# A change to a kernel

A Trainium2 kernel in raw Bass. Each change is traced through the code before it is run; then its result is given, and at the end why.

## The inputs

From the reference program:

~~~python
D_MODEL = 1024
BATCH = 1
SEQ = 512
DEPTH = 1
CHUNK = 64
HEAD_DIM = 64
Q_BLOCK = 128
A_HEADS = 4
A_QK = A_HEADS * 2 * HEAD_DIM
A_WIDTH = A_HEADS * 2 * HEAD_DIM
B_HEADS = 8
B_KV_HEADS = 2
B_WINDOW_CHUNKS = 2
B_WIDTH = B_HEADS * HEAD_DIM
B_KV = B_KV_HEADS * HEAD_DIM
C_HEADS = 8
C_LEFT_CHUNKS = 8
C_WIDTH = C_HEADS * HEAD_DIM
C_MAX_REL = 256
C_REL_SIZE = C_MAX_REL + CHUNK
T5_BUCKETS = 32
T5_MAX_DIST = 128
D_FF = 2816
CONV_W = 3
N_BRANCHES = 3
EPS = 1e-6
NEG_INF = -1e30
IN_SIZES = [A_QK, A_QK, A_WIDTH, B_WIDTH, B_KV, B_KV, C_WIDTH, C_WIDTH, C_WIDTH]
IN_COLS = sum(IN_SIZES)
SPLIT_POINTS = [int(v) for v in np.cumsum(IN_SIZES)[:-1]]
kernel_name = "hybrid_gated_streaming_encoder"
_drawn_inputs = setup_inputs
def setup_inputs(seed: int = 0) -> dict:
    key = jax.random.key(seed)
    ks = jax.random.split(key, 24)
    def nrm(k, shape, scale):
        return jax.random.normal(k, shape, jnp.float32) * scale
    return {
        'x': nrm(ks[0], (BATCH, SEQ, D_MODEL), 1.0),
        'w_in': nrm(ks[1], (DEPTH, D_MODEL, IN_COLS), D_MODEL ** -0.5),
        'lambda_q1': nrm(ks[2], (DEPTH, HEAD_DIM), 0.1),
        'lambda_k1': nrm(ks[3], (DEPTH, HEAD_DIM), 0.1),
        'lambda_q2': nrm(ks[4], (DEPTH, HEAD_DIM), 0.1),
        'lambda_k2': nrm(ks[5], (DEPTH, HEAD_DIM), 0.1),
        'subln_g': 1.0 + nrm(ks[6], (DEPTH, 2 * HEAD_DIM), 0.02),
        't5_table': nrm(ks[7], (T5_BUCKETS, A_HEADS + B_HEADS), 0.5),
        'sinks': nrm(ks[8], (DEPTH, B_HEADS), 0.5),
        'c_rel_table': nrm(ks[9], (DEPTH, C_REL_SIZE, C_HEADS), 0.5),
        'w_proj_a': nrm(ks[10], (DEPTH, A_WIDTH, D_MODEL), A_WIDTH ** -0.5),
        'w_proj_b': nrm(ks[11], (DEPTH, B_WIDTH, D_MODEL), B_WIDTH ** -0.5),
        'w_proj_c': nrm(ks[12], (DEPTH, C_WIDTH, D_MODEL), C_WIDTH ** -0.5),
        'w_gate': nrm(ks[13], (DEPTH, D_MODEL, N_BRANCHES * D_MODEL), D_MODEL ** -0.5),
        'b_gate': nrm(ks[14], (DEPTH, N_BRANCHES * D_MODEL), 0.1),
        'w_out': nrm(ks[15], (DEPTH, D_MODEL, D_MODEL), D_MODEL ** -0.5),
        'g_pre_mix': 1.0 + nrm(ks[16], (DEPTH, D_MODEL), 0.02),
        'g_post_mix': 1.0 + nrm(ks[17], (DEPTH, D_MODEL), 0.02),
        'g_pre_ffn': 1.0 + nrm(ks[18], (DEPTH, D_MODEL), 0.02),
        'g_post_ffn': 1.0 + nrm(ks[19], (DEPTH, D_MODEL), 0.02),
        'w_ffn_up': nrm(ks[20], (DEPTH, D_MODEL, 2 * D_FF), D_MODEL ** -0.5),
        'conv_w': nrm(ks[21], (DEPTH, CONV_W, 2 * D_FF), CONV_W ** -0.5),
        'conv_b': nrm(ks[22], (DEPTH, 2 * D_FF), 0.02),
        'w_ffn_down': nrm(ks[23], (DEPTH, D_FF, D_MODEL), D_FF ** -0.5),
    }
def setup_inputs(seed=0):
    import zlib
    import numpy as np
    out = dict(_drawn_inputs(seed))
    spreads = {}
    factors = {'subln_g': 3.289,
     'sinks': 64.0,
     'g_post_mix': 3.477,
     'g_pre_ffn': 3.493,
     'g_post_ffn': 17.39,
     'conv_b': 3.564}
    for name, (base, spread) in spreads.items():
        noise = np.random.default_rng([zlib.crc32(name.encode()), seed]).standard_normal(out[name].shape)
        drawn = base * np.exp(spread * noise) if base else spread * noise
        out[name] = __import__('jax').numpy.asarray(drawn.astype(out[name].dtype))
    for name, factor in factors.items():
        out[name] = (out[name] * factor).astype(out[name].dtype)
    return out
~~~

## The kernel

This version passes the check below. Parts that the changes do not touch are left out, as marked.

~~~python
import concourse.bass as bass
from concourse import mybir
from contextlib import ExitStack
ALU = mybir.AluOpType
ACT = mybir.ActivationFunctionType
F32 = mybir.dt.float32
F32R = mybir.dt.float32r
P = 128
SEQ, D = 512, 1024
CHUNK = 64
KT = D // P
TT = SEQ // P
FF = 2816
FT = FF // P
# ... lines 15 to 17 left out
RING = 4
# ... lines 19 to 28 left out
QA, KA, VA, QB, KB, VB, QC, KC, VC = 0, 512, 1024, 1536, 2048, 2176, 2304, 2816, 3328
Y_HI, Y_LO = 0, UNITS
QK_PG, V_PG, PT_PG, K_LAST_PG = 24, 34, 38, 42
Q_LO_PG = Y_HI + 10
MIX_HI, MIX_LO = 24, 32
PLAIN = 2
# ... lines 35 to 40 stand in the diff
LAST_PAIR_AT = 6
DOWN_SLOTS = (2, 3, 0)
DOWN_ORDER = (0, 2, 3, 1)
BY_TILE, BY_PRODUCT = 3, 2
N_PAGES = 2 * FT
SC_BANK, PT_BANK, O_BANK, G_BANK = 0, 2, 4, 6
P_PAGE, YTOK_PAGE, BIAS_PAGE = 0, 2, 4
SINK_OUT = 256
T_ATT = 3 * 9 + 3 * 3 + 2
T_MIX = 4 * KT
T_OUT = KT
T_UP = 2 * FT
B_MIX = T_ATT
B_OUT = B_MIX + T_MIX
B_UP = B_OUT + T_OUT
B_DOWN = B_UP + T_UP
# ... lines 57 to 111 left out
def build_encoder(nc, x, w_in, lambda_q1, lambda_k1, lambda_q2, lambda_k2, subln_g, t5_table, sinks,
# ... lines 113 to 126 left out
    with ExitStack() as ctx:
        def sb(name, shape, dtype=F32):
            return ctx.enter_context(nc.sbuf_tensor(name, shape, dtype))
        def sem(name):
            return ctx.enter_context(nc.semaphore(name))
        raw = sb("ring_raw", [P, RING, 1024])
        whi = sb("ring_hi", [P, RING, 1024], F32R)
        wlo = sb("ring_lo", [P, RING, 1024], F32R)
        u_hi = sb("u_hi", [P, KT, SEQ], F32R)
        u_lo = sb("u_lo", [P, KT, SEQ], F32R)
        pages = sb("pages", [P, N_PAGES, 512], F32R)
        scratch = sb("scratch", [P, 8, 512])
        wide = sb("wide", [P, 8, 512])
        v_feat = sb("v_feat", [P, SEQ])
        ident = sb("ident", [P, P])
        cols = sb("cols", [P, 4 * 44 + 24])
# ... lines 143 to 164 left out
        psum = ctx.enter_context(nc.psum_tensor("banks", [P, 8, 512], F32))
# ... lines 166 to 196 left out
        first_tokens, mixed_sums = wide[:, 0, :], wide[:, 1, :]
        second_raw = wide[:, 2:4, :].rearrange("p h n -> p (h n)")[:, 0:768]
# ... lines 199 to 211 left out
        def down_part(n, part):
            hi, lo = down_buffer(n)
            return hi[:, 512 * part:512 * part + 512], lo[:, 512 * part:512 * part + 512]
        def down_raw(n):
            row = raw[:, DOWN_SLOTS[n % 3], :]
# ... lines 217 to 258 left out
        def raw_quarter(row, col):
            return raw[:, SLOT[row], 512 * col:512 * col + 512]
        def weight_quarter(row, col):
            c = slice(512 * col, 512 * col + 512)
            return whi[:, SLOT[row], c], wlo[:, SLOT[row], c]
        def weight_form(q):
            if q == 1:
                return whi[:, SLOT[1], 0:512], wlo[:, SLOT[1], 0:512], wide[:, 1, :]
            if q == 2:
                return whi[:, SLOT[3], 512:1024], wlo[:, SLOT[3], 512:1024], wide[:, 0, :]
            pg = W_FORM_PG + 2 * (q - 3)
            return pages[:, pg, :], pages[:, pg + 1, :], raw_quarter(1, 0) if q == 3 else raw[:, SLOT[3], 512:1024]
        def u_quarter(row, col, ks):
            k, c = slice(4 * row + ks.start, 4 * row + ks.stop), slice(256 * col, 256 * col + 256)
            return u_hi[:, k, c], u_lo[:, k, c]
        def u_form(q, ks):
            if q == 4:
                return u_quarter(0, 1, ks)
            pg = U_FORM_PG[q - 1]
            c = ks.start // 2
            if ks.stop - ks.start == 2:
                return [pages[:, pg[i], :].rearrange("p (k n) -> p k n", k=2) for i in (c, 2 + c)]
            return [pages[:, pg[i], 256 * (ks.start % 2):256 * (ks.start % 2) + 256].unsqueeze(1) for i in (c, 2 + c)]
        def u_raw(q, c):
            pg = ((3, 4, 7, 5), (0, 1, 6, 2))[c][q]
# ... lines 284 to 289 stand in the diff
        small_loaded = [sem(f"small_loaded{i}") for i in range(9)]
        raw_loaded = [sem(f"raw_loaded{r}") for r in range(RING)]
        bias_loaded = [sem(f"bias_loaded{r}") for r in range(4)]
        dist_stored = sem("dist_stored")
        h_loaded = sem("h_loaded")
        gains_loaded = sem("gains_loaded")
        gain_ffn_loaded = sem("gain_ffn_loaded")
        stored = sem("stored")
        w_hi_done = sem("w_hi_done")
        w_lo_done = sem("w_lo_done")
# ... lines 300 to 302 left out
        tile_used = sem("tile_used")
# ... lines 304 to 315 left out
        xs_done = sem("xs_done")
        xs_turned = sem("xs_turned")
        u_hi_done = sem("u_hi_done")
        u_lo_done = sem("u_lo_done")
# ... lines 320 to 362 left out
        w_form_hi = sem("w_form_hi")
        w12_lo = sem("w12_lo")
        w34_lo = sem("w34_lo")
        p_done = sem("p_done")
        p_copied = sem("p_copied")
        gate_sums = sem("gate_sums")
# ... lines 369 to 374 stand in the diff
        act_hi = sem("act_hi")
        act_lo = sem("act_lo")
        down_done = sem("down_done")
        act_sums = sem("act_sums")
        h_stored = sem("h_stored")
        h_again = [sem(f"h_again{t}") for t in range(TT)]
        act2_stored = sem("act2_stored")
# ... lines 382 to 428 left out
        def _(sp):
# ... lines 430 to 455 left out
            def load_bias(b, head):
                pg = BIAS_PAGE + b % 4
# ... lines 458 to 476 left out
            for t, (kind, n) in enumerate(TILES):
# ... lines 478 to 492 left out
                else:
                    q, k, v, u0 = first[branch(n)]
                    step = 0 if kind != "q" and branch(n) == "B" else P * (n - u0)
                    col = {"q": q, "k": k, "v": v}[kind] + step
                    by_k(t, t % RING, win_v[:, :, col:col + P])
# ... lines 498 to 515 left out
            for k in range(KT):
                ring_free(B_OUT + k)
                if k < RING:
                    quarters_free(KT, k)
                by_row(B_OUT + k, (B_OUT + k) % RING, wout_v[:, k, :])
            def load_up(i):
                for j in range(2):
# ... lines 523 to 528 stand in the diff
                sp.dma_start(act2_dram[i], second_raw).then_inc(act2_stored, 16)
            for i in range(2):
                load_up(i)
            for t in range(TT):
                sp.wait_ge(h_done, t + 1)
                sp.dma_start(h_dram[t], x_tok[:, t, :]).then_inc(h_stored, 16)
# ... lines 535 to 537 left out
            def load_down(n):
# ... lines 539 to 544 left out
                for dst, c in zip(down_raw(n), (slice(0, 512), slice(512, 1024))):
# ... lines 546 to 557 left out
            def load_second(m):
                if m == 0:
                    sp.wait_ge(act2_stored, 16 * (FH - 1))
                    sp.wait_ge(h_stored, 16 * TT)
# ... lines 562 to 591 left out
        def _(pool):
# ... lines 593 to 598 left out
            def w_lo(t, r):
                pool.wait_ge(w_hi_done, t + 1)
                for i in range(LO_PIECES):
                    c = slice(1024 // LO_PIECES * i, 1024 // LO_PIECES * (i + 1))
                    last = pool.tensor_tensor(wlo[:, r, c], raw[:, r, c], whi[:, r, c].bitcast(F32), ALU.subtract)
                last.then_inc(w_lo_done, 1)
# ... lines 605 to 642 left out
            for s in range(SLOTS):
# ... lines 644 to 656 left out
                if s == TT * 8 + 1:
                    pool.wait_ge(pv_done, TT * 8)
                    pool.wait_ge(w_lo_done, sum(split_slot(t) <= s for t in range(T_ATT + RING)))
                    pool.memset(pages[0:CHUNK, PT_PG:PT_PG + 4, P:2 * P].bitcast(F32), 0.0).then_inc(probs_cleared, 1)
                    pool.wait_ge(probs_cleared, 1)
                if s in (TT * 7, TT * 8):
                    h = s // TT - 7
                    pool.wait_ge(biased, 2 * s)
                    pool.wait_ge(w_lo_done, sum(split_slot(t) <= s for t in range(T_ATT + RING)))
                    pool.memset(scratch[0:CHUNK, BIAS_PAGE + 2 * h:BIAS_PAGE + 2 * h + 2, DIAG - CHUNK:DIAG], NEG)\
                        .then_inc(mask_b_done, 1)
                    pool.wait_ge(mask_b_done, h + 1)
            for t in range(RING):
                if split_slot(T_ATT + t) == SLOTS:
                    w_lo(T_ATT + t, (T_ATT + t) % RING)
            def half_low(dst, src, hi):
                for i in range(2):
                    c = slice(256 * i, 256 * (i + 1))
                    last = pool.tensor_tensor(dst[:, c], src[:, c], hi[:, c].bitcast(F32), ALU.subtract)
                return last
            def quarter_low(t, row, col):
                pool.wait_ge(w_hi_done, t + 1)
                hi, lo = weight_quarter(row, col)
                half_low(lo, raw_quarter(row, col), hi).then_inc(w_lo_done, 1)
            def form_low(n, q, count):
                pool.wait_ge(w_form_hi, count)
                hi, lo, src = weight_form(q)
                half_low(lo, src, hi).then_inc(w12_lo, 1)
            for m in range(1, KT):
                w_lo(mix_tile(m, 0), SLOT[0])
                if m < PLAIN:
                    w_lo(mix_tile(m, 1), SLOT[1])
# ... lines 689 to 692 left out
                    quarter_low(mix_tile(m, 1), 1, 1)
                w_lo(mix_tile(m, 2), SLOT[2])
                quarter_low(mix_tile(m, 3), 3, 0)
            for k in range(KT):
                w_lo(B_OUT + k, (B_OUT + k) % RING)
            for t in range(TT):
# ... lines 699 to 705 stand in the diff
                rstd(3, t)
            t, c = DOWN_ORDER[-1], norm_count(3, DOWN_ORDER[-1])
            ms = norm_ms[:, 3, t:t + 1]
            pool.wait_ge(squares, c)
            pool.tensor_scalar(ms, norm_ss[:, 3, t:t + 1], 1.0 / D, EPS, ALU.mult, ALU.add).then_inc(mean_done, 1)
            pool.wait_ge(squares, c + 1)
            pool.wait_ge(mean_done, c)
            pool.tensor_scalar(last_ss[:], last_ss[:], 1.0 / D, ms, ALU.mult, ALU.add).then_inc(mean_done, 1)
# ... lines 714 to 717 left out
        def _(act):
            def w_hi(t, r, n):
                act.wait_ge(raw_loaded[r], 32 * (n + 1))
                act.copy(whi[:, r, :], raw[:, r, :]).then_inc(w_hi_done, 1)
            def w_hi_at(t):
                if t >= RING:
                    act.wait_ge(tile_used, t - RING + 1)
                w_hi(t, t % RING, t // RING)
# ... lines 726 to 729 left out
            def u_high(t, done):
                act.wait_ge(xs_turned, done + t + 1)
                act.copy(u_hi[:, :, t * P:(t + 1) * P], turned_tokens(t, done)).then_inc(u_hi_done, 1)
# ... lines 733 to 739 left out
            def u_high_first(part):
                act.wait_ge(xs_turned, part + 1)
                act.copy(u_hi[:, 4 * part:4 * part + 4, 0:2 * P], first_turned(part)).then_inc(u_hi_done, 1)
            u_high_first(0)
            act.wait_ge(raw_loaded[0], 32)
            act.copy(whi[:, 0, 0:512], raw[:, 0, 0:512]).then_inc(first_half_hi, 1)
            u_high_first(1)
            act.copy(whi[:, 0, 512:1024], raw[:, 0, 512:1024]).then_inc(w_hi_done, 1)
# ... lines 748 to 795 left out
            def probs_high(s):
                u, qt = divmod(s, TT)
                maps = 1 if branch(u) == "A" else 2
                _, blocks = keys_of(u, qt)
# ... lines 800 to 811 left out
            def y_high_a(u):
                act.wait_ge(y_turned, u + 1)
                act.wait_ge(lam_done, 3)
                act.activation(tiled(pages[:, Y_HI + u, :]), turned_rows(turn_bank(u + 1)), ACT.Copy,
                               scale=sub_col[:]).then_inc(y_hi, 1)
# ... lines 817 to 884 left out
            def weight_forms_high(m):
                n = m - PLAIN
                for i, q in enumerate((2, 1, 3, 4)):
# ... lines 888 to 890 left out
                    hi, _, src = weight_form(q)
# ... lines 892 to 904 left out
            def mix_unit(m):
# ... lines 906 to 910 left out
                for c in range(4):
# ... lines 912 to 917 left out
                    if c < 2:
                        act.activation(sg[:, 1 + c, :], psum[:, 4 * j + c, :], ACT.Sigmoid,
                                       bias=gate_bias(m, c)).then_inc(gates_ready, 1)
# ... lines 921 to 980 left out
            def w_hi_early(t):
                act.wait_ge(raw_loaded[t % RING], 32 * (t // RING + 1))
                act.copy(split_tile(t)[0], raw[:, t % RING, :]).then_inc(w_hi_done, 1)
            for t in range(B_UP, B_UP + RING - 1):
                w_hi_early(t)
            def sq_out(t):
                if t < TT - 1:
                    act.wait_ge(wout_done, t + 1)
                else:
                    act.wait_ge(tile_used, B_OUT + KT)
# ... lines 991 to 995 left out
            w_hi_early(B_UP + RING - 1)
# ... lines 997 to 1007 left out
            def ffn_unit(f, i, j, more=True):
                first = B_UP + 2 * j
                fc = (0 if i is None else i) + FH * j
                for c in range(2):
                    t = first + c if i is None else i * 4 + (first + c)
                    n = (first + c) // RING if i is None else i + (first + c) // RING
                    act.wait_ge(tile_used, t + 1)
                    if i is not None and c == 0:
                        act.wait_ge(conv, f * 5 - 5)
                    act.activation(wide[:, 4 + 2 * j + c, :], psum[:, 2 * j + c, :], ACT.Identity,
                                   scale=cols[:, 88:132][:, ds(fc + FT * c)],
                                   bias=cols[:, 132:176][:, ds(fc + FT * c)]).then_inc(taps, 1)
                    if more:
                        w_hi(t, (first + c) % RING, n + 1)
                act.wait_ge(conv, f * 5 + 2)
                act.activation(wide[:, 4 + 2 * j, :], wide[:, 4 + 2 * j, :], ACT.Gelu_apprx_tanh).then_inc(gelu_done, 1)
            def split_tokens(i):
                act.wait_ge(act_sums, i * 4 + 2)
# ... lines 1026 to 1035 stand in the diff
            def buffer_free(n):
                if n == 0:
                    act.wait_ge(tile_used, B_DOWN - 2)
                elif n < 4:
                    act.wait_ge(tile_used, B_DOWN)
                else:
                    act.wait_ge(down_used, n - 3)
            def split_first(n):
                buffer_free(n)
                act.wait_ge(down_loaded[n % 3], 32 * (n // 3 + 1))
                act.copy(down_part(n, 0)[0], down_raw(n)[0]).then_inc(down_hi, 1)
                act.wait_ge(t_sums, 3 * n + 2)
                act.copy(down_part(n, 1)[0], down_raw(n)[1]).then_inc(down_hi, 1)
                act.copy(down_part(n, 3)[0], half_raw(n)).then_inc(down_hi, 1)
                act.wait_ge(t_sums, 3 * n + 3)
                act.copy(down_part(n, 2)[0], t2_page(n)).then_inc(down_hi, 1)
            def split_second(m):
# ... lines 1053 to 1055 left out
                act.copy(down_buffer(n)[0][:, 0:1024], raw[:, DOWN_SLOTS[n % 3], :]).then_inc(down2_hi, 1)
                act.wait_ge(t4_sums, m + 1)
                act.copy(down_part(n, 2)[0], t2_page(m)).then_inc(down2_hi, 1)
                if m < FH - 1:
                    act.wait_ge(act2_loaded[m % 2], 16 * (m // 2 + 1))
                act.copy(pass2_parts(m)[0], second_again(m)).then_inc(down2_hi, 1)
            ffn_unit(2 * FH - 2, FH - 1, 0, False)
            split_first(0)
            ffn_unit(2 * FH - 1, FH - 1, 1, False)
            for n in range(1, FH):
                split_first(n)
                if n == LAST_PAIR_AT:
                    split_tokens(FH - 1)
# ... lines 1069 to 1071 left out
            for t in range(2):
                act.copy(kept_part(t), psum[:, M1_BANKS[t], :]).then_inc(m1_copied, 1)
            split_second(1)
            for t, src in enumerate(e21_parts):
                act.wait_ge(e21_done, t + 1)
                act.copy(psum[:, M7_BANKS[t], :], src).then_inc(e21_back, 1)
# ... lines 1078 to 1089 left out
        def _(dve):
            sub = ALU.subtract
# ... lines 1092 to 1112 left out
            for part in range(2):
                ks = slice(4 * part, 4 * part + 4)
# ... lines 1115 to 1148 left out
            def proj_low(g):
# ... lines 1150 to 1153 left out
                if kind == "q":
                    for m in range(2):
# ... lines 1156 to 1159 left out
                        if n < 8:
                            hi, lo = pages[half_rows(m), q_page(n, m), :], pages[half_rows(m), q_lo_page(n, m), :]
                        else:
                            hi, lo = (pages[half_rows(part), q_page(n, m), :] for part in range(2))
# ... lines 1164 to 1181 left out
            def probs_low(s):
                u, qt = divmod(s, TT)
                maps = 1 if branch(u) == "A" else 2
                _, blocks = keys_of(u, qt)
# ... lines 1186 to 1197 left out
            def y_low_a(u):
                dve.wait_ge(y_hi, u + 1)
                hi, lo = tiled(pages[:, Y_HI + u, :].bitcast(F32)), tiled(pages[:, Y_LO + u, :])
                dve.scalar_tensor_tensor(out=lo, in0=turned_rows(turn_bank(u + 1)), scalar=sub_col[:],
                                         in1=hi, op0=ALU.mult, op1=sub).then_inc(y_lo, 1)
            def y_low(s):
# ... lines 1204 to 1210 left out
                for by_v_hi, _, rows, to in y_parts(u, qt // 2):
                    lo = pages[rows, Y_LO + u, to].rearrange("p (t n) -> p t n", t=2)
                    last = dve.tensor_tensor(lo, by_v_hi, rest[rows], ALU.add)
                last.then_inc(y_lo, 1)
            def y_sum_c(s):
                dve.wait_ge(y_copied, s - 4 * TT + 1)
                by_hi, _, by_v_lo = y_bank_c(s)
# ... lines 1218 to 1330 left out
            def u_forms(c):
                ks, at = slice(2 * c, 2 * c + 2), 8 * c
                r11, r12, r21, r22 = (u_raw(q, c) for q in range(4))
                for dst, row, col in ((r11, 0, 0), (r12, 0, 1), (r21, 1, 0), (r22, 1, 1)):
                    hi, lo = u_quarter(row, col, ks)
# ... lines 1336 to 1343 left out
            def u_forms_low(c, which, count):
                dve.wait_ge(u_form_hi, count)
                for q in which:
                    hi, lo = u_form(q, slice(2 * c, 2 * c + 2))
                    dve.tensor_tensor(lo, u_raw(U_RAW[q], c), hi.bitcast(F32), sub).then_inc(u_form_lo, 1)
            def weight_sums(m):
# ... lines 1350 to 1358 left out
                s1, s2 = weight_form(1)[2], weight_form(2)[2]
# ... lines 1360 to 1362 left out
            def weight_sums_rest(m):
                n = m - PLAIN
                s2, s3, s4 = (weight_form(q)[2] for q in (2, 3, 4))
# ... lines 1366 to 1368 left out
            def weight_forms_low(m):
                n = m - PLAIN
                for i, q in enumerate((3, 4)):
                    dve.wait_ge(w_form_hi, 4 * n + 3 + i)
                    hi, lo, src = weight_form(q)
# ... lines 1374 to 1448 left out
            def scale(n, t, dst, gain=g_post):
                dve.wait_ge(squares, norm_count(n, t))
                dve.tensor_tensor(dst, bank2(t), gain, ALU.mult).then_inc(scaled, 1)
            def residual(n, t, src, count, parts=1):
                dve.wait_ge(scaled, count)
                dve.wait_ge(rstd_done, norm_count(n, t))
                for i in range(parts):
                    c = slice(i * D // parts, (i + 1) * D // parts)
                    dve.scalar_tensor_tensor(out=x_tok[:, t, c], in0=src[:, c], scalar=norm_rstd[:, n, t:t + 1],
                                             in1=x_tok[:, t, c], op0=ALU.mult, op1=ALU.add).then_inc(h_done, 1)
# ... lines 1459 to 1462 left out
            def scale_out(t):
                if t >= 1:
                    dve.wait_ge(h_done, t)
                scale(1, t, tmp)
            def early_low(c):
                t = B_UP + c
                dve.wait_ge(w_hi_done, t + 1)
                dve.wait_ge(w_lo_done, t)
                hi, lo = split_tile(t)
                dve.tensor_tensor(lo, raw[:, t % RING, :], hi.bitcast(F32), sub).then_inc(w_lo_done, 1)
# ... lines 1473 to 1481 left out
            early_low(3)
            xs_ffn(1)
            scale_out(2)
            residual(1, 2, tmp, 3)
            u_low(1, TT)
            scale_out(3)
# ... lines 1488 to 1497 stand in the diff
                        if back == 2:
                            dve.wait_ge(conv, f * 5 + (2 * c + 1))
                        tap = cols[:, 44 * (2 - back):44 * (3 - back)]
                        fc = (0 if i is None else i) + (FH * j + FT * c)
                        tap = tap[:, fc:fc + 1] if isinstance(fc, int) else tap[:, bass.ds(fc, 1)]
                        dve.scalar_tensor_tensor(out=y[:, back:SEQ], in0=psum[:, 2 * j + c, 0:SEQ - back], scalar=tap,
                                                 in1=y[:, back:SEQ], op0=ALU.mult, op1=ALU.add).then_inc(conv, 1)
            def ffn_product(f, j, dst):
                dve.wait_ge(gelu_done, f + 1)
                dve.wait_ge(conv, f * 5 + 4)
                dve.tensor_tensor(dst, wide[:, 4 + 2 * j, :], wide[:, 5 + 2 * j, :], ALU.mult).then_inc(conv, 1)
            def token_sums(i):
                a11, a21, a12, a22 = (src[:, c] for src in (first_tokens, second_raw)
                                      for c in (slice(0, 256), slice(256, 512)))
                s1, s2, s4 = mixed_sums[:, 0:256], mixed_sums[:, 256:512], second_raw[:, 512:768]
                dve.wait_ge(conv, i * 10 + 10)
                dve.tensor_tensor(s1, a21, a22, ALU.add).then_inc(act_sums, 1)
                dve.tensor_tensor(a21, a11, a21, sub).then_inc(act_sums, 1)
                dve.wait_ge(act_sums, i * 4 + 1)
                dve.tensor_tensor(s2, s1, a11, sub).then_inc(act_sums, 1)
                dve.wait_ge(act_sums, i * 4 + 3)
                dve.tensor_tensor(s4, a12, s2, sub).then_inc(act_sums, 1)
                for part, src in enumerate((first_tokens, mixed_sums)):
                    dve.wait_ge(act_hi, i * 2 + (part + 1))
                    dve.tensor_tensor(pages[:, i * 4 + (2 * part + 1), :], src,
                                      pages[:, i * 4 + 2 * part, :].bitcast(F32), sub).then_inc(act_lo, 1)
            def ffn_pair(i):
                k = 0 if i is None else i
                ffn_taps(k * 2, i, 0)
                ffn_product(k * 2, 0, first_tokens)
                ffn_taps(k * 2 + 1, i, 1)
                if i is not None:
# ... lines 1530 to 1537 stand in the diff
                    dve.wait_ge(tile_used, B_DOWN - 2)
                elif n < 4:
                    dve.wait_ge(tile_used, B_DOWN)
                else:
                    dve.wait_ge(down_used, n - 3)
            def split_first(n):
                b11, b12 = down_raw(n)
# ... lines 1545 to 1548 left out
                dve.tensor_tensor(b22, b22, b12, sub).then_inc(t_sums, 1)
                dve.tensor_tensor(b12, b12, b11, sub).then_inc(t_sums, 1)
                dve.wait_ge(down_hi, 4 * n + 1)
                hi, lo = down_part(n, 0)
                dve.tensor_tensor(lo, b11, hi.bitcast(F32), sub).then_inc(b11_lo, 1)
                dve.wait_ge(t_sums, 3 * n + 1)
                dve.tensor_tensor(t2_page(n), b22, b11, ALU.add).then_inc(t_sums, 1)
                dve.wait_ge(down_hi, 4 * n + 2)
                hi, lo = down_part(n, 1)
                dve.tensor_tensor(lo, b12, hi.bitcast(F32), sub).then_inc(t1_lo, 1)
                dve.wait_ge(down_hi, 4 * n + 3)
                hi, lo = down_part(n, 3)
                dve.tensor_tensor(lo, b22, hi.bitcast(F32), sub).then_inc(t3_lo, 1)
                dve.wait_ge(down_hi, 4 * n + 4)
                hi, lo = down_part(n, 2)
                dve.tensor_tensor(lo, t2_page(n), hi.bitcast(F32), sub).then_inc(t2_lo, 1)
            def fourth_sum(m):
# ... lines 1566 to 1568 left out
                dve.tensor_tensor(t4, down_raw(n)[0], t4, sub).then_inc(t4_sums, 1)
            def split_second(m):
# ... lines 1571 to 1575 left out
                hi, lo = (part[:, 0:1024] for part in down_buffer(n))
                dve.tensor_tensor(lo, raw[:, DOWN_SLOTS[n % 3], :], hi.bitcast(F32), sub).then_inc(b21_lo, 1)
                if m + 1 < FH:
                    fourth_sum(m + 1)
                dve.wait_ge(down2_hi, 3 * m + 2)
                hi, lo = down_part(n, 2)
                dve.tensor_tensor(lo, t2_page(m), hi.bitcast(F32), sub).then_inc(t4_lo, 1)
                dve.wait_ge(down2_hi, 3 * m + 3)
                hi, lo = pass2_parts(m)
# ... lines 1585 to 1591 stand in the diff
            dve.wait_ge(act2_stored, 16 * (FH - 1))
            ffn_product(2 * FH - 1, 1, second_raw[:, 0:512])
            for n in range(2, FH):
                split_first(n)
                if n == LAST_PAIR_AT:
                    token_sums(FH - 1)
            split_second(0)
            def keep_u2(t):
                dve.wait_ge(m1_copied, t + 1)
                dve.tensor_tensor(kept_part(t), psum[:, M6_BANKS[t], :], kept_part(t), ALU.add).then_inc(u2_done, 1)
            def make_e21(t, dst):
                dve.wait_ge(u2_done, t + 1)
                dve.tensor_tensor(dst, psum[:, M7_BANKS[t], :], kept_part(t), ALU.add).then_inc(e21_done, 1)
            def add_m5(t, e21):
                dve.wait_ge(e21_done, t + 1)
                dve.tensor_tensor(psum[:, M6_BANKS[t], :], psum[:, M5_BANKS[t], :], e21, ALU.add).then_inc(c22_done, 1)
                dve.tensor_tensor(psum[:, M5_BANKS[t], :], psum[:, M5_BANKS[t], :], kept_part(t), ALU.add)\
# ... lines 1609 to 1640 left out
        def _(pe):
# ... lines 1642 to 1737 left out
            def pv(s):
                u, qt = divmod(s, TT)
                _, blocks = keys_of(u, qt)
# ... lines 1741 to 1781 left out
            def turn_probs(s):
# ... lines 1783 to 1794 left out
                for m in range(maps):
                    for b, (kt, p0, nk) in enumerate(blocks):
                        col = kt * P + p0 - k0 + (SINK_OUT + 1 if branch(u) == "B" else 0)
# ... lines 1798 to 1852 left out
            def branch_product(m, br, bank):
                c, h = ((2, 0), (2, 1), (3, 0))[br]
                r = SLOT[c]
                for k in range(4):
                    pg = 4 * br + k
# ... lines 1858 to 1876 left out
            def one_of_seven(bank, w_parts, u_parts, onto=False):
                dst = psum[:, bank, 0:256]
                for k in range(4):
                    c = slice(P * k, P * (k + 1))
                    w_h, w_l = w_parts[0][:, c], w_parts[1][:, c]
                    u_h, u_l = (u[:, 0, :] for u in u_parts(slice(k, k + 1)))
                    if not onto:
                        mm = triple(dst, w_h, w_l, u_h, u_l, k == 0, k == 3)
                    else:
                        pe.matmul(dst, w_h, u_h, start=False, stop=False, skip_group_check=True)
                        pe.matmul(dst, w_h, u_l, start=False, stop=False, skip_group_check=True)
                        mm = pe.matmul(dst, w_l, u_h, start=False, stop=False, skip_group_check=True)
                return mm
            def quarter(row, col):
                return lambda ks: u_quarter(row, col, ks)
# ... lines 1892 to 1936 left out
            for k in range(RING):
# ... lines 1938 to 1946 left out
                mm.then_inc(tile_used, 1)
            pe.wait_ge(mix_lo, KT)
            for t in range(TT):
                for k in range(RING, KT):
                    pe.wait_ge(w_lo_done, B_OUT + k + 1)
# ... lines 1952 to 1955 left out
                    if t == TT - 1:
                        mm.then_inc(tile_used, 1)
                    if t >= 2 and k == RING + 1:
                        turn_tokens(t - 2, TT, xs_ffn_page[t - 2])
            def ffn_unit(f, i, j):
                first = B_UP + 2 * j
                if i is not None:
                    pe.wait_ge(conv, f * 5 - 6)
                for c in range(2):
                    r = (first + c) % RING
                    pe.wait_ge(w_lo_done, first + c + 1 if i is None else i * 4 + (first + c + 1))
                    for k in range(KT):
                        mm = triple(psum[:, 2 * j + c, :], whi_k[:, r, k, :], wlo_k[:, r, k, :],
                                    u_hi[:, k, :], u_lo[:, k, :], k == 0, k == KT - 1)
                    mm.then_inc(tile_used, 1)
            def up_half(c, h):
                pe.wait_ge(w_lo_done, B_UP + c + 1)
                half = slice(2 * P * h, 2 * P * (h + 1))
                w_hi_t, w_lo_t = (w.rearrange("p (k n) -> p k n", n=P) for w in split_tile(B_UP + c))
# ... lines 1975 to 1977 left out
                if h == 1:
                    mm.then_inc(tile_used, 1)
            pe.wait_ge(u_lo_done, TT + 2)
            for c in range(RING):
                up_half(c, 0)
                if c in (1, 2):
                    turn_tokens(c + 1, TT, xs_ffn_page[c + 1])
# ... lines 1985 to 1991 stand in the diff
                pg = 4 * k + 2 * (i // 2)
                c = slice(256 * (i % 2), 256 * (i % 2) + 256)
                return pages[:, pg, c], pages[:, pg + 1, c]
            def second_tokens(m, i):
                return [part[:, 256 * i:256 * i + 256] for part in pass2_parts(m)]
            def product(bank, t, act_parts, w_parts, start, stop):
                c = slice(P * t, P * t + P)
                return triple(psum[:, bank, :], act_parts[0][:, c], act_parts[1][:, c], *w_parts, start, stop)
            def product_onto(bank, t, act_parts, w_parts):
                c, dst = slice(P * t, P * t + P), psum[:, bank, :]
# ... lines 2002 to 2030 left out
            for t in range(2):
                pe.wait_ge(conv, 5 * (FT - 2 + t) + 4)
# ... lines 2033 to 2118 left out
~~~

## The check

Each version is built for the chip and then run in the instruction-level simulator with its race detector on. The run must end, and the outputs must be finite and agree with the reference within bounds. A version can fail by a data race, a semaphore race, a deadlock, NaN or inf, wrong values, a read of memory that it has not written, or a refusal by the build. The simulator fills memory that was never written with NaN and refuses most reads of bytes that still belong to an earlier tile. The race detector takes semaphore waits and drains, with what follows from them, as order. Queue order serves between TensorE's matmuls and transposes, except in the row-tile case below; on another engine it does not order a compute instruction's write after an earlier compute instruction's read, whatever the distance. It also counts as data races, when nothing orders them, two engines on one PSUM bank and 32-partition quadrant, reads included; two matmuls from different row tiles of one tiling mode into one bank and quadrant; and two Pool instructions in which different Q7 cores both read or both write the same 16 partitions, the cores being counted from each operand's start partition. A wait on an engine's compute instruction covers its earlier compute instructions. Most reads of SBUF or PSUM bytes last written under another tensor's name are refused, padding included.

## Change 1, to the kernel above

~~~diff
--- before.py
+++ after.py
@@ -35,6 +35,9 @@
 U_FORM_PG = ((26, 27, 28, 29), (30, 31, 34, 35), (36, 37, 38, 39))
 W_FORM_PG = 40
 EARLY_PG = 6
+SEVEN_UP = range(2, 6)
+T_FORM_PG = 24
+W_BANK, E_BANK, GATE_BANK, UP_BANK = 4, 5, 2, 3
 FH = FT // 2
 PASS2_PG = (0, 3, 6, 9)
 JUNK_PG = 12
@@ -284,6 +287,27 @@
             return scratch[:, pg, :].rearrange("p (k n) -> p k n", k=2)
         U_RAW = {1: 0, 3: 1, 4: 2, 2: 3}
         p1_sum, p5_sum = v_feat[:, 0:256], v_feat[:, 256:512]
+        UP_SLOT = [(B_UP + 2 + c) % RING for c in range(2)]
+        def up_tile(i, c):
+            return B_UP + 4 * i + 2 + c
+        def up_raw(row, col):
+            return raw[:, UP_SLOT[row], 512 * col:512 * col + 512]
+        def up_quarter(row, col):
+            c = slice(512 * col, 512 * col + 512)
+            return whi[:, UP_SLOT[row], c], wlo[:, UP_SLOT[row], c]
+        def up_form(q):
+            if q == 1:
+                return whi[:, UP_SLOT[1], 0:512], wlo[:, UP_SLOT[1], 0:512], scratch[:, 0, :]
+            if q == 4:
+                return pages[:, 22, :], pages[:, 23, :], scratch[:, 2, :]
+            pg = W_FORM_PG + 2 * (q - 2)
+            return pages[:, pg, :], pages[:, pg + 1, :], scratch[:, 1, :] if q == 2 else up_raw(1, 0)
+        def t_form(q, ks):
+            pg, c = T_FORM_PG + 4 * (q - 1), ks.start // 2
+            if ks.stop - ks.start == 2:
+                return [pages[:, pg + i, :].rearrange("p (k n) -> p k n", k=2) for i in (c, 2 + c)]
+            return [pages[:, pg + i, 256 * (ks.start % 2):256 * (ks.start % 2) + 256].unsqueeze(1) for i in (c, 2 + c)]
+        fifth_copy, u2_copy = v_feat[:, 0:256], v_feat[:, 256:512]
         def half_rows(m):
             return slice(CHUNK * m, CHUNK * (m + 1))
         x_loaded = [sem(f"x_loaded{t}") for t in range(TT)]
@@ -369,6 +393,15 @@
         wout_done = sem("wout_done")
         scaled = sem("scaled")
         h_done = sem("h_done")
+        t_form_sums = sem("t_form_sums")
+        t_form_hi = sem("t_form_hi")
+        t_form_lo = sem("t_form_lo")
+        up_sums = sem("up_sums")
+        up_form_hi = sem("up_form_hi")
+        up_form_lo = sem("up_form_lo")
+        up_prod = sem("up_prod")
+        up_copied = sem("up_copied")
+        up_edge = sem("up_edge")
         taps = sem("taps")
         conv = sem("conv")
         gelu_done = sem("gelu_done")
@@ -523,6 +556,12 @@
                     for c in range(2):
                         t = i * 4 + (B_UP + 2 * j + c)
                         ring_free(t)
+                        if j == 1 and i - 1 in SEVEN_UP:
+                            n = i - 1 - SEVEN_UP[0]
+                            if c == 0:
+                                sp.wait_ge(up_sums, 4 * n + 4)
+                            else:
+                                sp.wait_ge(up_form_lo, 4 * n + 3)
                         by_k(t, (B_UP + 2 * j + c) % RING, up_v[:, :, i + (FH * j + FT * c), :])
             def store_second(i):
                 sp.wait_ge(act_sums, 4 * i + 4)
@@ -699,7 +738,19 @@
                 rstd(1, t)
                 rstd(2, t)
             pool.wait_ge(w_lo_done, B_UP + RING)
-            with pool.Fori(0, (T_UP - RING) // 4, 1) as i:
+            def up_lows(i):
+                for t in range(B_UP + 4 * i, B_UP + 4 * i + 3):
+                    w_lo(t, t % RING)
+                t = up_tile(i, 1)
+                if i in SEVEN_UP:
+                    pool.wait_ge(w_hi_done, t + 1)
+                    hi, lo = up_quarter(1, 1)
+                    half_low(lo, up_raw(1, 1), hi).then_inc(w_lo_done, 1)
+                else:
+                    w_lo(t, t % RING)
+            for i in range(1, SEVEN_UP[-1] + 1):
+                up_lows(i)
+            with pool.Fori(SEVEN_UP[-1], FH - 1, 1) as i:
                 for j in range(4):
                     w_lo(i * 4 + (B_UP + RING + j), (B_UP + RING + j) % RING)
             for t in DOWN_ORDER[:-1]:
@@ -1026,10 +1077,87 @@
                 act.copy(pages[:, i * 4, :], first_tokens).then_inc(act_hi, 1)
                 act.wait_ge(act_sums, i * 4 + 3)
                 act.copy(pages[:, i * 4 + 2, :], mixed_sums).then_inc(act_hi, 1)
+            def tap(i, j, c):
+                fc = i + FH * j + FT * c
+                act.activation(wide[:, 4 + 2 * j + c, :], psum[:, 2 * j + c, :], ACT.Identity,
+                               scale=cols[:, 88 + fc:89 + fc], bias=cols[:, 132 + fc:133 + fc]).then_inc(taps, 1)
+            def gelu(i, j):
+                act.wait_ge(conv, 5 * (2 * i + j) + 2)
+                act.activation(wide[:, 4 + 2 * j, :], wide[:, 4 + 2 * j, :], ACT.Gelu_apprx_tanh).then_inc(gelu_done, 1)
+            def whole_high(t):
+                w_hi(t, t % RING, t // RING)
+            def plain_tap(i, j, c):
+                act.wait_ge(tile_used, B_UP + 4 * i + 2 * j + c + 1)
+                if c == 0:
+                    act.wait_ge(conv, 5 * (2 * i + j) - 5)
+                tap(i, j, c)
+            def first_unit(i):
+                plain_tap(i, 0, 0)
+                whole_high(B_UP + 4 * (i + 1))
+                gelu(i, 0)
+                plain_tap(i, 0, 1)
+                whole_high(B_UP + 4 * (i + 1) + 1)
+            def last_quarter_high(i):
+                t = up_tile(i, 1)
+                act.wait_ge(raw_loaded[UP_SLOT[1]], 32 * (t // RING + 1))
+                act.copy(up_quarter(1, 1)[0], up_raw(1, 1)).then_inc(w_hi_done, 1)
+            def up_forms_high(i):
+                n = i - SEVEN_UP[0]
+                for q in range(1, 5):
+                    act.wait_ge(up_sums, 4 * n + q)
+                    if n >= 1:
+                        act.wait_ge(up_prod, 5 * (n - 1) + q + 1)
+                    hi, _, src = up_form(q)
+                    act.copy(hi, src).then_inc(up_form_hi, 1)
+            def seven_up(i):
+                n, more = i - SEVEN_UP[0], i + 1 in SEVEN_UP
+                act.wait_ge(up_prod, 5 * n + 1)
+                act.wait_ge(conv, 5 * (2 * i - 1) + 2)
+                act.copy(psum[:, GATE_BANK, 0:256], psum[:, W_BANK, 0:256]).then_inc(up_copied, 1)
+                act.wait_ge(up_prod, 5 * n + 2)
+                if n >= 1:
+                    act.wait_ge(up_edge, 2 * n)
+                act.copy(fifth_copy, psum[:, E_BANK, 0:256]).then_inc(up_copied, 1)
+                act.wait_ge(up_prod, 5 * n + 3)
+                act.copy(u2_copy, psum[:, W_BANK, 0:256]).then_inc(up_copied, 1)
+                act.wait_ge(tile_used, up_tile(i, 0) + 1)
+                whole_high(up_tile(i + 1, 0))
+                act.wait_ge(up_prod, 5 * n + 4)
+                act.wait_ge(conv, 5 * (2 * i - 1) + 4)
+                act.copy(psum[:, UP_BANK, 0:256], psum[:, W_BANK, 0:256]).then_inc(up_copied, 1)
+                if more:
+                    up_forms_high(i + 1)
+                act.wait_ge(up_edge, 2 * n + 2)
+                act.wait_ge(conv, 5 * (2 * i))
+                tap(i, 1, 0)
+                act.wait_ge(tile_used, up_tile(i, 1) + 1)
+                tap(i, 1, 1)
+                if more:
+                    last_quarter_high(i + 1)
+                else:
+                    whole_high(up_tile(i + 1, 1))
+                gelu(i, 1)
+            def t_forms_high(c):
+                act.wait_ge(t_form_sums, 6 * c + 10)
+                for q in range(1, 5):
+                    act.copy(t_form(q, slice(2 * c, 2 * c + 2))[0], u_raw(U_RAW[q], c)).then_inc(t_form_hi, 1)
             for j in range(2):
                 ffn_unit(j, None, j)
+                t_forms_high(j)
             split_tokens(0)
-            with act.Fori(1, FH - 1, 1) as i:
+            first_unit(1)
+            plain_tap(1, 1, 0)
+            whole_high(up_tile(2, 0))
+            plain_tap(1, 1, 1)
+            last_quarter_high(2)
+            gelu(1, 1)
+            split_tokens(1)
+            up_forms_high(2)
+            for i in SEVEN_UP:
+                first_unit(i)
+                seven_up(i)
+                split_tokens(i)
+            with act.Fori(SEVEN_UP[-1] + 1, FH - 1, 1) as i:
                 for j in range(2):
                     ffn_unit(i * 2 + j, i, j)
                 split_tokens(i)
@@ -1488,10 +1616,62 @@
             residual(1, 3, tmp, 4)
             xs_ffn(2)
             xs_ffn(3)
+            def t_sums_first(c):
+                for q, row in ((0, 0), (2, 1)):
+                    hi, lo = u_quarter(row, 0, slice(2 * c, 2 * c + 2))
+                    dve.tensor_tensor(u_raw(q, c), hi.bitcast(F32), lo.bitcast(F32), ALU.add).then_inc(t_form_sums, 1)
+            def t_sums_rest(c):
+                r11, r12, r21, r22 = (u_raw(q, c) for q in range(4))
+                at = 4 + 6 * c
+                for q, row in ((1, 0), (3, 1)):
+                    hi, lo = u_quarter(row, 1, slice(2 * c, 2 * c + 2))
+                    dve.tensor_tensor(u_raw(q, c), hi.bitcast(F32), lo.bitcast(F32), ALU.add).then_inc(t_form_sums, 1)
+                dve.wait_ge(t_form_sums, at + 2)
+                dve.tensor_tensor(r11, r12, r11, sub).then_inc(t_form_sums, 1)
+                dve.tensor_tensor(r12, r22, r12, sub).then_inc(t_form_sums, 1)
+                dve.wait_ge(t_form_sums, at + 4)
+                dve.tensor_tensor(r22, r22, r11, sub).then_inc(t_form_sums, 1)
+                dve.wait_ge(t_form_sums, at + 5)
+                dve.tensor_tensor(r21, r21, r22, sub).then_inc(t_form_sums, 1)
+            def t_forms_low(c):
+                for q in range(1, 5):
+                    dve.wait_ge(t_form_hi, 4 * c + q)
+                    hi, lo = t_form(q, slice(2 * c, 2 * c + 2))
+                    dve.tensor_tensor(lo, u_raw(U_RAW[q], c), hi.bitcast(F32), sub).then_inc(t_form_lo, 1)
+            def up_weight_sums(i):
+                n = i - SEVEN_UP[0]
+                for c in range(2):
+                    dve.wait_ge(raw_loaded[UP_SLOT[c]], 32 * (up_tile(i, c) // RING + 1))
+                s1, s2, s3, s4 = (up_form(q)[2] for q in range(1, 5))
+                dve.tensor_tensor(s1, up_raw(1, 0), up_raw(1, 1), ALU.add).then_inc(up_sums, 1)
+                dve.wait_ge(up_sums, 4 * n + 1)
+                dve.tensor_tensor(s2, s1, up_raw(0, 0), sub).then_inc(up_sums, 1)
+                dve.tensor_tensor(s3, up_raw(0, 0), up_raw(1, 0), sub).then_inc(up_sums, 1)
+                dve.wait_ge(up_sums, 4 * n + 2)
+                dve.tensor_tensor(s4, up_raw(0, 1), s2, sub).then_inc(up_sums, 1)
+            def up_forms_low(i):
+                n = i - SEVEN_UP[0]
+                for q in range(1, 5):
+                    dve.wait_ge(up_form_hi, 4 * n + q)
+                    hi, lo, src = up_form(q)
+                    dve.tensor_tensor(lo, src, hi.bitcast(F32), sub).then_inc(up_form_lo, 1)
+            def up_edges(i):
+                n = i - SEVEN_UP[0]
+                dve.wait_ge(up_copied, 4 * n + 4)
+                dve.tensor_tensor(psum[:, UP_BANK, 256:512], psum[:, W_BANK, 0:256], fifth_copy, ALU.add)\
+                   .then_inc(up_edge, 1)
+                dve.wait_ge(up_prod, 5 * n + 5)
+                dve.tensor_tensor(psum[:, GATE_BANK, 256:512], psum[:, E_BANK, 0:256], u2_copy, ALU.add)\
+                   .then_inc(up_edge, 1)
             u_low(2, TT)
+            dve.wait_ge(h_stored, 16 * TT)
+            dve.wait_ge(xs_done, 2 * TT)
+            t_sums_first(0)
+            t_sums_first(1)
             u_low(3, TT)
-            def ffn_taps(f, i, j):
-                for c in range(2):
+            t_sums_rest(0)
+            def ffn_taps(f, i, j, only=(0, 1)):
+                for c in only:
                     y = wide[:, 4 + 2 * j + c, :]
                     dve.wait_ge(taps, f * 2 + (c + 1))
                     for back in (1, 2):
@@ -1530,8 +1710,32 @@
                     dve.wait_ge(act2_stored, i * 16)
                 ffn_product(k * 2 + 1, 1, second_raw[:, 0:512])
                 token_sums(k)
-            ffn_pair(None)
-            with dve.Fori(1, FH - 1, 1) as i:
+            ffn_taps(0, None, 0, (0,))
+            t_sums_rest(1)
+            ffn_taps(0, None, 0, (1,))
+            ffn_product(0, 0, first_tokens)
+            ffn_taps(1, None, 1)
+            ffn_product(1, 1, second_raw[:, 0:512])
+            token_sums(0)
+            for i in range(1, SEVEN_UP[-1] + 1):
+                ffn_taps(2 * i, i, 0, (0,))
+                if i == 1:
+                    t_forms_low(0)
+                else:
+                    up_forms_low(i)
+                ffn_taps(2 * i, i, 0, (1,))
+                ffn_product(2 * i, 0, first_tokens)
+                if i == 1:
+                    t_forms_low(1)
+                if i + 1 in SEVEN_UP:
+                    up_weight_sums(i + 1)
+                if i in SEVEN_UP:
+                    up_edges(i)
+                ffn_taps(2 * i + 1, i, 1)
+                dve.wait_ge(act2_stored, 16 * i)
+                ffn_product(2 * i + 1, 1, second_raw[:, 0:512])
+                token_sums(i)
+            with dve.Fori(SEVEN_UP[-1] + 1, FH - 1, 1) as i:
                 ffn_pair(i)
             def buffer_free(n):
                 if n == 0:
@@ -1585,7 +1789,6 @@
                 dve.tensor_tensor(lo, second_again(m), hi.bitcast(F32), sub).then_inc(act2_lo, 1)
             ffn_taps(2 * FH - 2, FH - 1, 0)
             ffn_product(2 * FH - 2, 0, first_tokens)
-            dve.wait_ge(h_stored, 16 * TT)
             split_first(0)
             ffn_taps(2 * FH - 1, FH - 1, 1)
             split_first(1)
@@ -1985,7 +2188,37 @@
             pe.wait_ge(u_lo_done, 2 * TT)
             for c in range(RING):
                 up_half(c, 1)
-            with pe.Fori(1, FT // 2, 1) as i:
+            def turned(q):
+                return lambda ks: t_form(q, ks)
+            def seven_up(i):
+                n = i - SEVEN_UP[0]
+                pe.wait_ge(w_lo_done, up_tile(i, 0) + 1)
+                one_of_seven(W_BANK, up_quarter(0, 0), quarter(0, 0)).then_inc(up_prod, 1)
+                if n == 0:
+                    pe.wait_ge(t_form_lo, 8)
+                else:
+                    pe.wait_ge(up_edge, 2 * n)
+                pe.wait_ge(up_form_lo, 4 * n + 1)
+                one_of_seven(E_BANK, up_form(1), turned(1)).then_inc(up_prod, 1)
+                pe.wait_ge(up_form_lo, 4 * n + 2)
+                pe.wait_ge(up_copied, 4 * n + 1)
+                one_of_seven(W_BANK, up_form(2), turned(2), True).then_inc(up_prod, 1)
+                one_of_seven(GATE_BANK, up_quarter(0, 1), quarter(1, 0), True).then_inc(tile_used, 1)
+                pe.wait_ge(up_form_lo, 4 * n + 3)
+                pe.wait_ge(up_copied, 4 * n + 3)
+                one_of_seven(W_BANK, up_form(3), turned(3), True).then_inc(up_prod, 1)
+                pe.wait_ge(up_form_lo, 4 * n + 4)
+                one_of_seven(E_BANK, up_form(4), quarter(1, 1), True).then_inc(up_prod, 1)
+                pe.wait_ge(w_lo_done, up_tile(i, 1) + 1)
+                pe.wait_ge(up_copied, 4 * n + 4)
+                pe.wait_ge(up_edge, 2 * n + 1)
+                one_of_seven(UP_BANK, up_quarter(1, 1), turned(4), True).then_inc(tile_used, 1)
+            for j in range(2):
+                ffn_unit(2 + j, 1, j)
+            for i in SEVEN_UP:
+                ffn_unit(2 * i, i, 0)
+                seven_up(i)
+            with pe.Fori(SEVEN_UP[-1] + 1, FT // 2, 1) as i:
                 for j in range(2):
                     ffn_unit(i * 2 + j, i, j)
             def mixed_tokens(k, i):
~~~

### Trace

**Step 1. Hunks in order.**
- Constants: SEVEN_UP = 2..5, T_FORM_PG 24, banks W 4, E 5, GATE 2, UP 3.
- Helpers: UP_SLOT, up_raw, up_quarter, up_form (pages 22, 23, 40 to 43, scratch 0 to 2, whi/wlo slot 1), t_form (pages 24 to 39), and two halves of v_feat.
- Nine semaphores.
- SP: extra waits on up_sums and up_form_lo before reloading raw slots 0 and 1.
- Pool: up_lows for i = 1..5, then Fori from 5.
- ACT: t_forms_high, up_forms_high, seven_up; i = 1..5 unrolled.
- DVE: t_sums, t_forms_low, up_weight_sums, up_forms_low, up_edges; h_stored wait moved earlier.
- PE: seven_up for i = 2..5, Fori from 6.

**Step 2. Numbers.** T_ATT = 38, B_OUT = 70, B_UP = 78, B_DOWN = 122, FH = 11. UP_SLOT = [80 % 4, 81 % 4] = [0, 1]. up_tile(i, c) = 80 + 4i + c, so the pairs are 88/89, 92/93, 96/97 and 100/101.

**Step 3. Do the split counts stay in tile order?** ACT splits 82 to 85 in the first two units, then 86, 87, 88 and quarter 89 at i = 1. At i = 2 it splits 90, 91, 92, quarter 93. At i = 5 it splits 102, 103, 104 and whole 105. The loop from i = 6 starts at 78 + 24 + 4 = 106. Pool's up_lows(1) covers 82 to 85, and up_lows(5) covers 98 to 101. `pool.Fori(SEVEN_UP[-1], FH - 1, 1)` runs 102 to 121. Both end at 122, so the counts agree.

**Step 4. Can the raw reload come too early?** The body of ring_free is left out. For tile 92 SP also waits `up_sums, 4 * n + 4` = 4, after the last sum reading slot 0. For tile 93 it waits up_form_lo 3, after form 3 has read raw(1, 0). Tile 105 waits for 15. The added form readers are covered. The SP loop at 535 to 537 is left out. `store_second` uses `4 * i + 4`; whether that loop is unrolled remains unseen.

**Step 5. Deadlock at i = 2?** DVE runs up_weight_sums(3) before up_edges(2). The PE's last product waits for up_edge 1. If loading tile 93 needed that product, there would be a cycle. The printed SP waits ask only for up_form_lo 3, which up_forms_low(2) supplies earlier. ACT splits quarter 89 at i = 1, so Pool's low part of it is free too. ring_free's line is unseen, but `w_hi_at` separately guards whi with tile_used, which fits a raw ring released by splitting. ACT's `up_prod, 5 * (n - 1) + q + 1` for n = 1, q = 4 asks for 5, the form 4 product, which needs only up_form_lo 4 and up_prod's predecessors. No cycle appears in the printed lines.

**Step 6. PSUM accumulation onto copied data.** ACT copies W into bank 2 columns 0:256, then the PE adds with start=False. The PSUM page of the Trainium skill states that ACT writes leave the bits alone and that a matmul adds where the bit is set. Unit (1, 1) wrote all 512 columns of banks 2 and 3. No later start occurs there during i = 2..5, so the bits remain set. Bank 5 starts afresh with each form 1 product and bank 4 with each first product.

**Step 7. Bank conflicts.** ACT's copy into bank 2 waits for conv 5(2i-1)+2, the previous gate taps; into bank 3 it waits for +4. DVE's first edge waits for up_copied 4n+4, and the PE touches bank 3 only after up_edge 2n+1. The second edge waits for up_prod 5n+5, after the bank 2 product, and ACT's tap waits for up_edge 2n+2. The next W product follows an ffn_unit that waits for conv 10i+4, behind both edges. Each operand is legal: DVE has one PSUM input and one SBUF input.

**Step 8. Pages and v_feat.** split_tokens(5) and token_sums(5) write pages 20 to 23, overlapping form 4 at 22 and 23. ACT reaches split_tokens(5) after tile_used for 101, behind the form 4 product, and the low writes wait for act_hi. t_form pages 24 to 39 are overwritten by token pages only at i = 6, after tile_used has passed 101. fifth_copy is rewritten after `up_edge, 2 * n`, which covers both v_feat halves.

**Step 9. Scratch pages between consecutive sevens.** DVE's up_forms_low(i) reads scratch 0, 1, 2, and up_weight_sums(i + 1) overwrites them. Between them are ffn_taps(…, (1,)) and ffn_product, whose waits on conv name later DVE instructions, which cover the earlier reads. That pairing is ordered for i = 2..4.

**Step 10. The same pages at the first seven.** u_raw(q, 1) lives in `(0, 1, 6, 2)`, so u_raw(0, 1) is scratch 0. At i = 1 DVE issues `t_forms_low(1)` and then, with nothing between, `up_weight_sums(2)`. With q = 1 and U_RAW[1] = 0, the former reads scratch 0 in `dve.tensor_tensor(lo, u_raw(U_RAW[q], c), …)`. The latter writes it in `dve.tensor_tensor(s1, up_raw(1, 0), up_raw(1, 1), ALU.add)`, since up_form(1)[2] is `scratch[:, 0, :]`.

Does a wait stand between? t_forms_low(1) waits for t_form_hi 5 to 8, all ACT increments from t_forms_high(1), which depends on t_form_sums 16 and not on these reads. up_weight_sums waits for raw_loaded[0] and [1] for tiles 88 and 89. In load_up(2), i - 1 = 1 is outside SEVEN_UP, so neither new SP wait applies. t_form_lo, the semaphore carrying these reads, is waited for only by the PE. The preceding ffn_product's conv waits were passed before the reads were issued.

So a DVE write follows a DVE read of the same 512 columns with queue order alone, which the check does not take as order. The three intervening instructions do not help, distance being explicitly no defence.

**Step 11. Is this unlike the unwaited pairs elsewhere?** In token_sums, a21 is read and then rewritten at once, but the rewriting instruction itself reads a21. Here s1 does not read scratch 0. scale_out, where tmp is overwritten without being read, has `dve.wait_ge(h_done, t)`. This contrast is an inference about the detector; the stated rule alone suffices for the finding.

**Step 12. The neighbours of that write.** s2 goes to scratch 1, read by q = 3, but after `up_sums, 4 * n + 1`, which covers earlier DVE work. s4 to scratch 2 waits likewise. Only s1 is exposed. ACT's read of scratch 0 is ordered through t_form_hi 5.

**Step 13. Moved h_stored wait.** SP stores h after load_up(1), whose splits come from the early tiles completed by early_low(3), and after h_done 4, from residual(1, 3), which precedes the wait. The removed late wait is subsumed. `xs_done, 2 * TT` orders xs_ffn before the first sums.

**Step 14. Weighing.** Counts, banks, forms and page reuse close on printed lines. The one open access is the write of s1 over scratch 0 at i = 1, after t_forms_low(1) has read it, and it is present on every schedule. The values would probably still be right, so the race detector would be what objects. The forecast is a data race; the remaining doubt is how the detector treats same-queue DVE reads followed by writes.

Verdict before the run: it fails with a data race (chance of passing: 32 in 100).

### Result

The version failed with a data race.

~~~text
RaceCondition: Single-core race (core 0)
READ(u_lo) without proper synchronization with prior op WRITE(u_lo) which is DVE instruction #831, but this READ is only synchronized with DVE instructions through #830.
Prior Instruction I-4563 : DVE TensorTensor wait:S[u_hi_done]>=7 out=[dt.float32r@u_lo_set+256:[[4096, 128], [512, 8], [1, 128]]] in=[dt.float32@banks_set+2048:[[4096, 128], [1, 1024]], dt.float32@u_hi_set+256:[[4096, 128], [512, 8], [1, 128]]] op=AluOpType.subtract  update:S[u_lo_done]++1
Current Instruction I-4572 : DVE TensorTensor out=[dt.float32@scratch_set+2048:[[4096, 128], [1, 512]]] in=[dt.float32@u_hi_set+256:[[4096, 128], [512, 2], [1, 256]], dt.float32@u_lo_set+256:[[4096, 128], [512, 2], [1, 256]]] op=AluOpType.add  update:S[t_form_sums]++1
Prior Instruction Traceback:
  File 
~~~

## Trying a fix

I-4563 is `u_low(2, TT)`: it waits for `u_hi_done` 7 = TT + 3, writes `u_lo` from column 256 and raises `u_lo_done`. I-4572 is the first addition of `t_sums_rest(0)`: output offset 2048 is scratch page 4, `u_raw(1, 0)`. It reads both tiles of `u_quarter(0, 1)`, yet no DVE wait passed between them covers #831. The added call `t_sums_rest(0)` sets this off; `u_low(3, TT)` is exposed too. A wait for `u_lo_done` 2 * TT inside the function covers both writers and also serves `t_sums_rest(1)`, while `t_sums_first` may still run before `u_low(3, TT)`. The traceback is cut. A related missing wait is step 10's: s1 overwrites scratch 0 after `t_forms_low(1)` reads it, so `t_form_lo` 8 is needed there.

~~~diff
--- before.py
+++ after.py
@@ -1624,4 +1624,5 @@
                 r11, r12, r21, r22 = (u_raw(q, c) for q in range(4))
                 at = 4 + 6 * c
+                dve.wait_ge(u_lo_done, 2 * TT)
                 for q, row in ((1, 0), (3, 1)):
                     hi, lo = u_quarter(row, 1, slice(2 * c, 2 * c + 2))
@@ -1644,4 +1645,6 @@
                     dve.wait_ge(raw_loaded[UP_SLOT[c]], 32 * (up_tile(i, c) // RING + 1))
                 s1, s2, s3, s4 = (up_form(q)[2] for q in range(1, 5))
+                if n == 0:
+                    dve.wait_ge(t_form_lo, 8)
                 dve.tensor_tensor(s1, up_raw(1, 0), up_raw(1, 1), ALU.add).then_inc(up_sums, 1)
                 dve.wait_ge(up_sums, 4 * n + 1)
~~~

The first wait names the increment of `u_low(3, TT)`, which also covers `u_low(2, TT)`; the PE already waits for the same total. The second names the eighth increment of `t_forms_low`, issued just before. Both sets of increments come from earlier DVE instructions, so neither wait adds a cycle. The remaining risk is a later race that the first one hid, on left-out lines such as `ring_free` or the page lists. The printed banks, counts and page reuse make a pass likely. Chance of passing: 77 in 100.

The patched version passed the check.

The pass bears out the cause and shows no further race hidden behind it; the patched version was not run on a chip. The `u_lo_done` wait cures the fault; in `t_sums_rest(1)` it has already been met. One wait just before `t_sums_rest(0)` would serve as well. The `t_form_lo` wait was not tested alone, so its need rests on step 10.

## Why change 1 failed

The rule, which the check states and the message applies, is that a DVE read must be ordered after the DVE write it depends on by a semaphore wait on that write or on a later DVE compute instruction, by a drain, or by what follows from these; queue order does not serve. Before the change the printed reader of these `u_lo` columns was the PE, behind `pe.wait_ge(u_lo_done, 2 * TT)`. The first halves need no such wait: `residual(1, 3, tmp, 4)` already covers them through `scaled`.

On a chip the effect is unclear. The Trainium skill's VectorE page says DRAIN does not make a same-engine read-after-write safe, with the stale part measured in a writer's tail. Five instructions follow `u_low(2, TT)`, but `u_low(3, TT)` directly precedes the sum, which reads k = 0 and 1 of eight.

The trace in hindsight. The failure kind was forecast, but by another pair. Step 10 decided on scratch page 0 at `up_weight_sums(2)`; the message names `u_lo`, read earlier by `t_sums_rest(0)`. The patched version guards step 10's pair with `dve.wait_ge(t_form_lo, 8)`; no run had that pair unguarded with the `u_lo` race gone.

Step 14 is false: "The one open access" omits the `u_lo` read. Step 13 traced `xs_done` for the first sums and never asked who wrote `u_lo`.

Step 7 is false: "waits for conv 10i+4, behind both edges". That count is reached by the taps of unit 2i, before `ffn_product(2 * i, …)` and `up_edges(i)`. The W bank is closed by `pe.wait_ge(up_edge, 2 * n + 1)`, the E bank by `pe.wait_ge(up_edge, 2 * n)`.

Steps 4 and 5 rested partly on the unseen `ring_free`.

To carry over. When new DVE instructions read a buffer that earlier DVE instructions wrote, find for each read every last writer of the columns it reads, and the semaphore wait or drain that orders the read after each, directly or through another engine. A wait that names a later DVE compute instruction than the writer serves too. A write over columns that an earlier DVE instruction read needs the same search.
